# A change to a kernel

A Trainium2 kernel in Tile. Each change is traced through the code before it is run; then its result is given, and at the end why.

## The inputs

From the reference program:

~~~python
D_MODEL = 1024
BATCH = 1
SEQ = 2048
DEPTH = 1
HEAD_DIM = 64
MIX_WIDTH = D_MODEL
FOX_HEADS = (MIX_WIDTH // 2) // HEAD_DIM
SWA_Q_HEADS = (MIX_WIDTH // 2) // HEAD_DIM
SWA_KV_HEADS = 2
SWA_GROUP = SWA_Q_HEADS // SWA_KV_HEADS
WINDOW = 128
Q_BLOCK = 128
ROPE_THETA = 10000.0
RMS_EPS = 1e-6
FOX_W = FOX_HEADS * HEAD_DIM
SWA_W = SWA_Q_HEADS * HEAD_DIM
SWA_KV_W = SWA_KV_HEADS * HEAD_DIM
IN_SIZES = (FOX_W, FOX_W, FOX_W, FOX_HEADS, FOX_W, SWA_W, SWA_KV_W, SWA_KV_W, SWA_W)
IN_WIDTH = FOX_W * 4 + FOX_HEADS + SWA_W * 2 + SWA_KV_W * 2
N_META = 16
MIX_WIDTH_2 = D_MODEL
ATTN_WIDTH = MIX_WIDTH_2 // 2
HGRN_WIDTH = MIX_WIDTH_2 - ATTN_WIDTH
ATTN_HEADS = 8
ATTN_HEAD_DIM = ATTN_WIDTH // ATTN_HEADS
KV_RANK = 128
IDX_HEADS = 4
IDX_DIM = 64
TOPK_MAX = 256
HGRN_EXPAND = 128
HGRN_HEADS = HGRN_WIDTH // HGRN_EXPAND
HGRN_CHUNK = 64
REL_BUCKETS = 32
REL_MAX_DIST = 128
DN_ALPHA = (2 * DEPTH) ** 0.25
DN_BETA = (8 * DEPTH) ** -0.25
EPS = 1e-6
def setup_inputs(seed=0):
    out = dict(first_inputs(seed))
    for name, value in second_inputs(seed + 1).items():
        if name != "x":
            out[name + "_2"] = value
    return out
def setup_inputs(seed=0):
    import zlib
    import numpy as np
    out = dict(_drawn_inputs(seed))
    spreads = {}
    factors = {'sinks': 8.0,
     'meta_tokens_2': 6.66,
     'rel_bias_2': 8.0,
     'kv_norm_g_2': 8.0,
     'hgrn_norm_g_2': 2.851,
     'ln_b_2': 2.676}
    for name, (base, spread) in spreads.items():
        noise = np.random.default_rng([zlib.crc32(name.encode()), seed]).standard_normal(out[name].shape)
        drawn = base * np.exp(spread * noise) if base else spread * noise
        out[name] = __import__('jax').numpy.asarray(drawn.astype(out[name].dtype))
    for name, factor in factors.items():
        out[name] = (out[name] * factor).astype(out[name].dtype)
    return out
~~~

## The kernel

This version passes the check below. Parts that the changes do not touch are left out, as marked.

~~~python
import math
from statistics import NormalDist
from contextlib import ExitStack
import numpy as np
import concourse.bass as bass
import concourse.tile as tile
from concourse import mybir
from concourse._compat import with_exitstack
F32 = mybir.dt.float32
F32R = mybir.dt.float32r
BF = mybir.dt.bfloat16
F16 = mybir.dt.float16
# ... lines 13 to 16 left out
AX = mybir.AxisListType
PSUM = bass.MemoryType.PSUM
DRAM = bass.MemoryType.DRAM
S = 2048
D = 1024
KK = D // 128
NT = S // 128
NG = S // 512
NEG = -1.0e30
SHIFT = 8.0 * math.log(2.0)
STEPS = (2.0 ** 15, 2.0 ** 4, 2.0 ** -7)
NK = S + 16
TOPK = 256
LATE = -800
# ... lines 31 to 35 left out
VA, ZA, QB, KB_, VB, ZB = 1024, 1544, 2056, 2568, 2696, 2824
def halves(c, heads):
    return [(c + 64 * h + 32 * a, 32) for a in range(2) for h in heads]
BLK1 = [("v", 0, [(VA, 256), (VB, 64), (1536, 8)]), ("v", 1, [(VA + 256, 256), (VB + 64, 64)]),
        ("ka", 0, [(512, 256)]), ("qa", 0, [(0, 256)]), ("ka", 1, [(768, 256)]), ("qa", 1, [(256, 256)]),
        ("kb", 0, halves(KB_, range(2))), ("qb", 0, halves(QB, range(4))), ("qb", 1, halves(QB, range(4, 8))),
# ... lines 42 to 49 stand in the diff
WPOOL = (True, True)
OFF = 8000
AHEAD = 2
# ... lines 53 to 68 stand in the diff
QCOST = ((106, 440), (150, 140))
def ap(t, off, pat):
    return bass.AP(tensor=t.tensor, offset=t.offset + off, ap=[list(p) for p in pat])
def f32(t):
    return t.bitcast(F32)
# ... lines 74 to 78 left out
def weave(main, side, lo=0.0, hi=1.0):
    n, m, done = len(main), len(side), 0
    for i, f in enumerate(main):
        f()
        x = ((i + 1) / n - lo) / (hi - lo)
        while done < m and done < x * m:
            side[done]()
            done += 1
    for f in side[done:]:
        f()
def consts(K):
# ... lines 90 to 93 left out
    K.idf = p.tile([128, 128], F32, name="idf")
    nc.vector.tensor_scalar(K.idf, jp, 0.0, None, op0=ALU.is_equal)
    K.idb = p.tile([128, 128], BF, name="idb")
    nc.vector.tensor_scalar(K.idb, jp, 0.0, None, op0=ALU.is_equal)
    K.idh = p.tile([128, 128], F16, name="idh")
    nc.vector.tensor_scalar(K.idh, jp, 0.0, None, op0=ALU.is_equal)
    js = p.tile([128, 128], I32, name="js")
    nc.gpsimd.iota(js, pattern=[[1, 128]], base=-127, channel_multiplier=1)
    K.jr = p.tile([128, 128], F32R, name="jr")
    nc.vector.tensor_scalar(K.jr, js, 0.0, None, op0=ALU.is_equal)
    K.jb = p.tile([128, 128], BF, name="jb")
    nc.vector.tensor_scalar(K.jb, js, 0.0, None, op0=ALU.is_equal)
    K.mR2 = p.tile([128, 256], BF, name="mR2")
    nc.vector.tensor_scalar(K.mR2[:, :128], jp, 0.0, NEG, op0=ALU.is_le, op1=ALU.mult)
    nc.vector.tensor_scalar(K.mR2[:, 128:], jp, 0.0, NEG, op0=ALU.is_gt, op1=ALU.mult)
    K.mT2 = p.tile([128, 256], BF, name="mT2")
    nc.vector.tensor_scalar(K.mT2[:, :128], jp, 0.0, NEG, op0=ALU.is_lt, op1=ALU.mult)
    nc.vector.tensor_scalar(K.mT2[:, 128:], jp, 0.0, NEG, op0=ALU.is_ge, op1=ALU.mult)
    K.mR = K.mR2[:, 128:]
    K.mT = K.mT2[:, :128]
    K.ones = p.tile([128, 128], F32, name="ones")
    nc.vector.memset(K.ones, 1.0)
    K.oneb = p.tile([128, 128], BF, name="oneb")
    nc.vector.memset(K.oneb, 1.0)
    K.mhalf = p.tile([128, 16], F32, name="mhalf")
    nc.vector.memset(K.mhalf, -0.5)
    K.sc = p.tile([128, KK], F32, name="sc")
    for n in ("hs", "hinv", "xs", "xinv", "os", "oinv", "as_", "ainv", "ows", "owinv", "cs", "cinv", "gs", "ginv"):
        setattr(K, n, p.tile([128, 1], F32, name=n))
    for n in ("fq", "fk", "fc", "fci", "sq", "sk", "sc_", "sci", "dq", "dk", "dc", "dci"):
        setattr(K, n, p.tile([128, 2], F32, name=n))
    K.hn, K.xn, K.clim = (p.tile([128, 1], F32, name=n) for n in ("hn", "xn", "clim"))
    K.shift = p.tile([128, 1], F32, name="shift")
    nc.vector.memset(K.shift, SHIFT)
    K.xss = p.tile([128, NT], F32, name="xss")
    K.bnd = p.tile([128, 8], F32, name="bnd")
    nc.vector.memset(K.bnd, 0.0)
    K.zm = p.tile([128, 4], F32, name="zm")
    K.qs = p.tile([128, 2], F32, name="qs")
    K.qeps = p.tile([128, 4], F32, name="qeps")
    K.vinv = p.tile([128, 8], F32, name="vinv")
    K.vinvb = p.tile([128, 2], F32, name="vinvb")
    K.zrow = [p.tile([128, 4, 66], F16, name=f"zrow{i}") for i in range(2)]
# ... lines 137 to 143 left out
def pow2(K, pool, pp, am, s, inv, tag="y"):
    nc = K.nc
    a = pool.tile([128, 1], F32, name="p2a", tag="p2a")
    nc.vector.tensor_reduce(a, am, axis=AX.X, op=ALU.max)
# ... lines 148 to 158 left out
    K.nc.vector.tensor_reduce(out, x, axis=AX.X if len(x.shape) == 2 else AX.XY, op=ALU.max, apply_absolute_value=True)
# ... lines 160 to 167 left out
def norm_scale(K, pool, rn, f, s, lim=None):
# ... lines 169 to 178 left out
def sum_scale(K, pool, pp, am, s, inv, tag, names=""):
# ... lines 180 to 191 left out
def load_w(K, pool, pp, src, off, n, hinv, tag="pp", dst=None, names="", raws=None, cols=False):
# ... lines 193 to 200 left out
        jk = pool.tile([128, 2, n], BF, name="wjk", tag="wjk", bufs=1 if names else 2)
        nc.scalar.activation(jk, raw, AF.Square, accum_out=am[:, b:b + 1])
# ... lines 203 to 210 left out
        nc.vector.tensor_reduce(cm, pc, axis=AX.X, op=ALU.max)
# ... lines 212 to 217 left out
        hi = (dst or pool).tile([128, 2, n], F16, name="whi", tag="whi" + names, bufs=4 if names else K.wbufs)
        lo = (dst or pool).tile([128, 2, n], F16, name="wlo", tag="wlo" + names, bufs=4 if names else K.wbufs)
# ... lines 220 to 231 left out
def stream(K, pool, pp, blocks, tag="pp", nxt=None):
    todo = [b for b in blocks if not callable(b)]
    def load():
        if todo:
            b = todo.pop(0)
            return load_w(K, pool, pp, *b[:4], tag=tag, cols=b[5])
    if nxt:
        todo.pop(0)
    nxt = nxt or load()
    for b in blocks:
        if callable(b):
            b()
        else:
            cur, nxt = nxt, load()
            b[4](*cur)
def mm3_T(K, ps, w, c0, h):
    nc = K.nc
    hhi, hlo = h
    m = ps.shape[0]
    for kk in range(KK):
        whi, wlo = (x[:, kk % 2, c0:c0 + m] for x in w[kk // 2])
        nc.tensor.matmul(ps, lhsT=whi, rhs=hhi[:, kk, :], start=kk == 0, stop=False)
        nc.tensor.matmul(ps, lhsT=whi, rhs=hlo[:, kk, :], start=False, stop=False)
        nc.tensor.matmul(ps, lhsT=wlo, rhs=hhi[:, kk, :], start=False, stop=kk == KK - 1)
# ... lines 256 to 260 left out
        nc.tensor.matmul(ps, lhsT=hhi[:, kk, s], rhs=whi, start=kk == 0, stop=False)
        nc.tensor.matmul(ps, lhsT=hhi[:, kk, s], rhs=wlo, start=False, stop=False)
        nc.tensor.matmul(ps, lhsT=hlo[:, kk, s], rhs=whi, start=False, stop=kk == KK - 1)
def split2(K, hi, lo, src, scale=1.0):
    nc = K.nc
    nc.scalar.activation(hi, src, AF.Copy, scale=scale)
# ... lines 267 to 274 left out
    rows, m = p.shape
# ... lines 276 to 278 left out
def load_k(K, t, d, h, c0, m, o=0):
    C = d.shape[2]
    K.nc.sync.dma_start(t[:64, :, o:o + m], ap(d, h * 128 * C + c0, [[2 * C, 64], [0, 2], [1, m]]))
    K.nc.sync.dma_start(t[64:, 1, o:o + m], ap(d, h * 128 * C + C + c0, [[2 * C, 64], [1, m]]))
def load_q(K, t, d, h, c0, m=512):
    C = d.shape[2]
    K.nc.sync.dma_start(t[:64], ap(d, h * 128 * C + c0, [[2 * C, 64], [C, 2], [1, m]]))
    K.nc.sync.dma_start(t[64:, 1], ap(d, h * 128 * C + c0, [[2 * C, 64], [1, m]]))
def prologue(K, A, h):
    nc, tc = K.nc, K.tc
    with ExitStack() as s2:
        prw = s2.enter_context(tc.tile_pool(name="prw", bufs=1, reuse_waits="tile"))
        pre = s2.enter_context(tc.tile_pool(name="pre", bufs=2, reuse_waits="tile"))
        pa = s2.enter_context(tc.tile_pool(name="pa", bufs=1, space=PSUM, reuse_waits="tile"))
# ... lines 293 to 305 left out
                jk = pre.tile([128, D], BF, name="jk", bufs=1)
# ... lines 307 to 312 left out
        pm = pa.tile([128, 16], F32, name="pm")
# ... lines 314 to 353 left out
                pt = pa.tile([128, 512], F32, name="pt", bufs=4)
# ... lines 355 to 361 left out
def blocks1(K, A, h, sp, wp, er, ps, pso, fa, cum):
# ... lines 363 to 387 left out
                    p = ps.tile([128, 512], F32, name="pp")
# ... lines 389 to 391 left out
    def rotated(kind, c0, m):
        def f(w, inv, rn):
            q, k, c, ci = (x[:, c0:c0 + 1] for x in (K.sq, K.sk, K.sc_, K.sci))
            if kind == "kb":
                angles(K, A, sp)
                norm_scale(K, wp, rn, K.hn, k)
                nc.vector.tensor_copy(K.sk[:, 1:2], k)
                inv = times(K, wp, "inv8", inv, k)
            else:
                norm_scale(K, wp, rn, times(K, wp, "hn8", K.hn, 8.0), q)
# ... lines 402 to 410 stand in the diff
                    nc.vector.scalar_tensor_tensor(x, p[a], inv[:m], tb[0], op0=ALU.mult, op1=ALU.mult)
                    nc.vector.scalar_tensor_tensor(y, p[1 - a], inv[:m], tb[1], op0=ALU.mult, op1=ALU.mult)
# ... lines 413 to 416 left out
    def values(kind, c0, n):
        def f(w, inv, rn):
# ... lines 419 to 429 left out
            for t in range(NT):
                p = ps.tile([128, 512], F32, name="pp")[:, :n]
                mm3_R(K, p, w, h[t // 4], slice((t % 4) * 128, (t % 4) * 128 + 128))
                rows = slice(t * 128, (t + 1) * 128)
# ... lines 434 to 456 left out
    for kind, c0, cols in BLK1:
# ... lines 458 to 463 left out
def const_rows(K, d, nh, r0, pool, x, name):
    R, C = d.shape[1:]
# ... lines 466 to 487 left out
    chi, clo = (er.tile([128, KK], F16, name=f"c{n}", bufs=1) for n in ("hi", "lo"))
    nc.vector.tensor_scalar(chi, K.sc, K.gs, None, op0=ALU.mult)
    nc.vector.scalar_tensor_tensor(clo, K.sc, K.gs, chi, op0=ALU.mult, op1=ALU.subtract)
    def block(b):
        def f(w, inv, rn):
            p = ps.tile([128, 512], F32, name="pp")[:1, :256]
# ... lines 494 to 548 left out
def fox_gates(K, A, sp, pp, fa, cum, tag):
    nc, tc = K.nc, K.tc
    tmp = sp.tile([128, 4, 128], F32, name="fg", tag="ra", bufs=4)
    e, mn, lt, bf, of = tmp[:, 0], tmp[:, 1], tmp[:, 2], tmp[:, 3, :8], tmp[:, 3, 8:9]
# ... lines 553 to 566 left out
    nc.vector.tensor_tensor_scan(c, K.ones, row, 0.0, op0=ALU.mult, op1=ALU.add)
# ... lines 568 to 570 left out
    am = sp.tile([128, 2], F32, name="cma", tag="a1")
    absmax(K, am[:, 0:1], cum)
# ... lines 573 to 579 stand in the diff
        self.turn = 0
        self.on = {}
    def pick(self, what, n):
        d = self.done[what]
# ... lines 584 to 586 left out
    def weights(self, s, ci, dst=None):
        K = self.K
        nc = K.nc
        m, n = s.shape
        p = self.pp.tile([128, 512], F32, name="p32")[:m, :n]
        hi, lo = (x[:m, :n] for x in dst or [self.pp.tile([128, 512], F16, name=x) for x in ("phi", "plo")])
        nc.scalar.activation(p, s, AF.Exp, scale=ci[:m], bias=K.shift[:m])
        if self.pick("hi", n):
            nc.scalar.copy(hi, p)
        else:
            nc.vector.tensor_copy(hi, p)
        e = nc.gpsimd if self.pick("lo", n) else nc.vector
        e.tensor_tensor(lo, p, hi, op=ALU.subtract)
        return hi, lo
    def max_rows(self, mx, qa):
        K = self.K
        nc = K.nc
        z = K.zrow[self.turn]
        self.turn ^= 1
        a, b = STEPS[:2]
        t = self.sm.tile([128, 4], F32, name="t32")
# ... lines 608 to 614 stand in the diff
        return z
    def pv(self, o, hi, lo, v, first=False, last=False):
        nc = self.K.nc
        kw = dict(skip_group_check=True)
        nc.tensor.matmul(o, lhsT=hi, rhs=v[:, :65], start=first, stop=False, **kw)
        nc.tensor.matmul(o[:, 1:65], lhsT=hi, rhs=v[:, 65:129], start=False, stop=False, **kw)
        nc.tensor.matmul(o, lhsT=lo, rhs=v[:, :65], start=False, stop=last, **kw)
    def norm(self, po, inv, h, dst, add=None, key="on"):
# ... lines 623 to 630 left out
        if h % 2 == 0:
            self.on[key] = self.sm.tile([128, 4, 128], F32, name=key, tag=key)
        on = self.on[key]
# ... lines 634 to 637 left out
def o_rows(d, ld, g, c):
    return ap(d, g * 512 * ld + c, [[ld, 128], [128 * ld, 4], [1, 128]])
class Swa:
    def __init__(self, K, A, op, sm, ps1, pst, pso, at):
        self.K, self.op, self.sm, self.ps1, self.pst, self.pso, self.at = K, op, sm, ps1, pst, pso, at
        self.sk = sm.tile([128, 8], F32, name="sk", bufs=1)
        nc = K.nc
        nc.sync.dma_start(self.sk, ap(A["sinks"], 0, [[0, 128], [1, 8]]))
        self.sks = sm.tile([128, 8], F32, name="sks", bufs=1)
        for g in range(2):
            nc.vector.tensor_scalar(self.sks[:, 4 * g:4 * g + 4], self.sk[:, 4 * g:4 * g + 4], K.sc_[:, g:g + 1], None,
                                    op0=ALU.mult)
        nc.vector.tensor_scalar(self.sk, self.sk, SHIFT, None, op0=ALU.add)
        self.ci = sm.tile([128, 2], F32, name="sci16", bufs=1)
        nc.vector.tensor_scalar(self.ci, K.sci, STEPS[1], None, op0=ALU.mult)
        self.keys = {}
    def load(self, g, kv):
        K, op = self.K, self.op
        nc = K.nc
        c0 = 128 if g == 0 else 0
        kc = slice(g * 512 - 128 + c0, g * 512 + 512)
        KK2 = op.tile([128, 2, 640], F16, name="sK")
        load_k(K, KK2, K.d_kb, kv, kc.start, 640 - c0, c0)
        nc.sync.dma_start(KK2[64:66, 0, c0:], K.d_kc[0][:, :640 - c0])
        KA, KB = KK2[:, 0], KK2[:, 1]
# ... lines 663 to 666 left out
        K, op, sm = self.K, self.op, self.sm
# ... lines 668 to 670 left out
        KA = self.keys[g, h // 4][0]
        Q = op.tile([128, 2, 512], F16, name="sQ")
        load_q(K, Q, K.d_qb, h, g * 512)
        nc.sync.dma_start(Q[64:66, 0], K.d_qx[0, :2])
        QA, QB = Q[:, 0], Q[:, 1]
        mx = sm.tile([128, 4], F32, name="smx")
        es = sm.tile([128, 4, 1], F32, name="es")
        def score(s):
            k0 = 128 if g == 0 and s == 0 else s * 128
            w = 128 if g == 0 and s == 0 else 256
            p = self.ps1.tile([128, 512], F32, name="p1")
            nc.tensor.matmul(p[:, :w], lhsT=QA[:66, s * 128:s * 128 + 128], rhs=KA[:66, k0:k0 + w],
                             start=True, stop=True)
            jk = sm.tile([128, 256], BF, name="jk", bufs=1)
            nc.vector.tensor_tensor_reduce(jk[:, :w], p[:, :w], K.mR2[:, 256 - w:], 1.0, self.sks[:, h:h + 1],
                                           op0=ALU.add, op1=ALU.max, accum_out=mx[:, s:s + 1])
        def rows():
            z = self.at.max_rows(mx, QA)
            nc.vector.scalar_tensor_tensor(es[:, :, 0], z[:, :, 64], STEPS[0] / STEPS[1], z[:, :, 65], op0=ALU.mult,
                                           op1=ALU.add)
            nc.scalar.activation(es, es, AF.Exp, scale=self.ci[:, h // 4:h // 4 + 1], bias=self.sk[:, h:h + 1])
        return (QA, QB, es), [lambda s=s: score(s) for s in range(4)] + [rows]
    def main(self, g, h, ops):
        K, at = self.K, self.at
        nc = K.nc
        QA, QB, es = ops
        KA, KB, v = self.keys[g, h // 4]
# ... lines 698 to 703 left out
        po = []
# ... lines 705 to 707 left out
            p = self.pst.tile([128, 512], F32, name="pst")
# ... lines 709 to 723 left out
        def norm():
            at.norm(po[0], K.vinvb[:, h // 4:h // 4 + 1], h, o_rows(K.d_o, D, g, 512 + h // 2 * 128), add=es, key="son")
        return [lambda: block(0), lambda: block(1), norm]
def phase_first(K, A, sk):
    nc, tc = K.nc, K.tc
    K.wbufs, K.rbufs, K.wpool = 8, 4, WPOOL[0]
    with ExitStack() as st, ExitStack() as sr:
        left = lambda s_, n: s_.enter_context(tc.tile_pool(name=n, bufs=2, reuse_waits="tile"))
        right = lambda n, b=2: sr.enter_context(tc.tile_pool(name=n, bufs=b, side="right", reuse_waits="tile"))
        hp = st.enter_context(tc.tile_pool(name="h", bufs=1, reuse_waits="tile"))
        h = [tuple(hp.tile([128, KK, 512], F16, name=f"h{n}{g}") for n in ("hi", "lo")) for g in range(NG)]
        wp, er = left(st, "w"), left(st, "er")
        psp = lambda n, b: sr.enter_context(tc.tile_pool(name=n, bufs=b, space=PSUM, reuse_waits="tile"))
        ps = psp("pp", 2)
# ... lines 738 to 742 left out
        sp = left(s2, "s")
# ... lines 744 to 767 left out
            def score(s, u):
                last = u == g
                w = (s + 1) * 128 if last else 512
                p = ps1.tile([128, 512], F32, name="p1")
                nc.tensor.matmul(p[:, :w], lhsT=QA[:69, s * 128:s * 128 + 128], rhs=KA[:69, u * 512:u * 512 + w],
                                 start=True, stop=not last)
                if last:
                    nc.tensor.matmul(p[:, w - 128:w], lhsT=K.idb, rhs=K.mR, start=False, stop=True)
                nc.vector.tensor_reduce(mu[:, s, u:u + 1], p[:, :w], axis=AX.X, op=ALU.max)
            def rows():
                mx = sm.tile([128, 4], F32, name="mx")
                nc.vector.tensor_reduce(mx, mu, axis=AX.X, op=ALU.max)
                at.max_rows(mx, QA)
# ... lines 781 to 799 left out
            def norm():
                at.norm(po, K.vinv[:, h:h + 1], h, o_rows(K.d_o, D, g, h // 2 * 128), key=f"on{g % 2}")
# ... lines 802 to 828 left out
        ep = sk.enter_context(tc.tile_pool(name="early", bufs=1, reuse_waits="tile"))
        wsel = sk.enter_context(tc.tile_pool(name="wsel", bufs=1, reuse_waits="tile"))
        so = sk.enter_context(ExitStack())
        wp = so.enter_context(tc.tile_pool(name="ow", bufs=1, reuse_waits="tile"))
        os_ = so.enter_context(tc.tile_pool(name="os", bufs=1, reuse_waits="tile"))
# ... lines 834 to 889 left out
def wo_scale(K, pool, pp, src, tag):
    nc = K.nc
    am = pool.tile([128, 16], F32, name="woa", tag="woa", bufs=1)
    for k in range(16):
        raw = pool.tile([128, 2, 256], F32, name="wraw", tag="wraw", bufs=K.rbufs)
        nc.sync.dma_start(raw, ap(src, k * 64 * D, [[512, 128], [1, 512]]).rearrange("p (a n) -> p a n", a=2))
        jk = pool.tile([128, 2, 256], BF, name="wjk", tag="wjk", bufs=2)
        nc.scalar.activation(jk, raw, AF.Square, accum_out=am[:, k:k + 1])
    sum_scale(K, pool, pp, am, K.ows, K.owinv, tag)
# ... lines 899 to 1001 left out
def phase_proj2(K, A, E, finish):
    nc, tc = K.nc, K.tc
    K.wbufs, K.rbufs, K.wpool = 6, 4, WPOOL[1]
    with ExitStack() as st:
        hp = st.enter_context(tc.tile_pool(name="h2", bufs=1, side="right", reuse_waits="tile"))
        sp = st.enter_context(tc.tile_pool(name="s2", bufs=2, side="right", reuse_waits="tile"))
        ss = st.enter_context(ExitStack())
        s1 = ss.enter_context(tc.tile_pool(name="set1", bufs=2, side="right", reuse_waits="tile"))
        pst = st.enter_context(tc.tile_pool(name="pst2", bufs=2, space=PSUM, reuse_waits="tile"))
        ps = st.enter_context(tc.tile_pool(name="ps2", bufs=2, space=PSUM, reuse_waits="tile"))
        pt = st.enter_context(tc.tile_pool(name="pt2", bufs=2, space=PSUM, reuse_waits="tile"))
        psc = st.enter_context(tc.tile_pool(name="psc", bufs=2, space=PSUM, reuse_waits="tile"))
# ... lines 1014 to 1045 left out
        def latent(p, m, col, inv):
# ... lines 1047 to 1059 left out
            pb = pt.tile([128, 512], F32, name="pt0")[:, :m]
# ... lines 1061 to 1076 left out
            for t in range(tn):
                tt = slice(t * 128, t * 128 + tw)
                pv = ps.tile([128, 512], F32, name="pp")[:tw]
# ... lines 1080 to 1086 left out
                split2(K, v2[:tw, :, 1:65], v2[:tw, :, 65:129], pv.rearrange("p (h d) -> p h d", h=8), 2.0 ** -20)
                t0 = 0 if tw < 128 else col // 128 + t + 1
                nc.sync.dma_start(ap(K.d_vf2, t0 * 129, [[(NT + 1) * 129, 128], [128 * (NT + 1) * 129, 8], [1, 129]]), v2)
# ... lines 1090 to 1096 stand in the diff
            def f(w, inv, rn):
                if kind in ("qa", "fh", "qh"):
                    if kind == "qa":
                        q, k, c, ci = (x[:, c0 // 256:c0 // 256 + 1] for x in (K.dq, K.dk, K.dc, K.dci))
# ... lines 1101 to 1143 left out
                for t in range(NT):
# ... lines 1145 to 1147 left out
                    rows = slice(t * 128, t * 128 + 128)
# ... lines 1149 to 1151 left out
                    else:
# ... lines 1153 to 1156 left out
                        nc.sync.dma_start(K.d_z2[rows, z0:z0 + 256], e)
            return f
        index = Index(K, s1, psc, wi)
        idx(0)
# ... lines 1161 to 1167 stand in the diff
            index.load(g)
            for i in range(max(2, 4 * g), 4 * g + 4):
# ... lines 1170 to 1174 left out
        ss.close()
        gn = sp.tile([128, 128], F32, name="gnb", bufs=1)
        nc.sync.dma_start(gn, ap(A["hgrn_norm_g"], 0, [[0, 128], [1, 128]]))
# ... lines 1178 to 1188 stand in the diff
    def __init__(self, K, sc, psc, wi):
        self.K, self.sc, self.psc, self.wi = K, sc, psc, wi
        self.KI = sc.tile([128, S], F16, name="KI", bufs=1)
# ... lines 1192 to 1339 left out
    def __init__(self, K, A, pool):
        self.K = K
        nc = K.nc
        self.good = pool.tile([128, NT - 2], F32, name="good")
        self.zq = pool.tile([128, 3, NT - 2], F32, name="zq")
        nc.sync.dma_start(self.zq, A["zq"])
        self.rank = pool.tile([128, 1, 8], F32, name="rank")
        nc.gpsimd.iota(self.rank[:, 0], pattern=[[1, 8]], base=1, channel_multiplier=0,
                       allow_small_or_imprecise_dtypes=True)
# ... lines 1349 to 1497 left out
class Hgrn:
    def __init__(self, K, A, st, py):
        nc, tc = K.nc, K.tc
        self.K, self.py = K, py
        self.st = st = st.enter_context(ExitStack())
        self.cp = cp = st.enter_context(tc.tile_pool(name="hgc", bufs=1, side="right", reuse_waits="tile"))
        self.lp = st.enter_context(tc.tile_pool(name="hgl", bufs=1, side="right", reuse_waits="tile"))
        self.sp = st.enter_context(tc.tile_pool(name="hgs", bufs=1, side="right", reuse_waits="tile"))
        self.mk = cp.tile([128, 7, 64], I32, name="lmk")
        nc.sync.dma_start(self.mk, A["lvl"])
        self.state = cp.tile([128, 4, 128], F32, name="state")
# ... lines 1509 to 1547 left out
    def chunk(self, t):
# ... lines 1549 to 1604 left out
        for c in range(2):
            cs = slice(c * 128, c * 128 + 128)
            po = self.py.tile([128, 512], F32, name="y")
# ... lines 1608 to 1625 left out
def rel_rows(K, A, sp, pp, tag):
# ... lines 1627 to 1641 left out
    rows = sp.tile([8, 512], BF, name="rbb", tag="ehi")
    nc.vector.tensor_copy(rows, f32(hi))
# ... lines 1644 to 1650 stand in the diff
        pp = st.enter_context(tc.tile_pool(name="dsp", bufs=3, reuse_waits="tile"))
        sm = st.enter_context(tc.tile_pool(name="dss", bufs=2, reuse_waits="tile"))
        cp = st.enter_context(tc.tile_pool(name="dsc", bufs=1, side="right", reuse_waits="tile"))
        os_ = st.enter_context(tc.tile_pool(name="gs", bufs=1, side="right", reuse_waits="tile"))
        wp = st.enter_context(tc.tile_pool(name="gw", bufs=1, reuse_waits="tile"))
        ps1 = st.enter_context(tc.tile_pool(name="dsp1", bufs=2, space=PSUM, reuse_waits="tile"))
        pst = st.enter_context(tc.tile_pool(name="dspt", bufs=3, space=PSUM, reuse_waits="tile"))
        pso = st.enter_context(tc.tile_pool(name="dspo", bufs=1, space=PSUM, reuse_waits="tile"))
# ... lines 1659 to 1780 stand in the diff
            xp = st.enter_context(tc.tile_pool(name="dsx", bufs=1, side="right", reuse_waits="tile"))
        xp = None
        def out2(t, n):
            rows = slice(t * 128, (t + 1) * 128)
# ... lines 1785 to 1801 left out
        def out2_last(t, x1, on):
            rows = slice(t * 128, (t + 1) * 128)
# ... lines 1804 to 1811 left out
        def norm2(t, x1):
# ... lines 1813 to 1820 left out
            nc.vector.tensor_scalar(r1, r1, ainv, None, op0=ALU.mult)
            nc.vector.scalar_tensor_tensor(x1, x1, ag[:, 0:1], lg, op0=ALU.subtract, op1=ALU.mult)
# ... lines 1823 to 1848 stand in the diff
            if i == 0:
                with tc.high_priority(offset=-3000):
                    whi, wlo = load_wo(K, wp, A["w_out_2"], os_, "y")
# ... lines 1852 to 1857 left out
            while fill and fill[0][0] <= done:
                _, p, f = fill.pop(0)
# ... lines 1860 to 1867 left out
def build(tc, A, out):
    nc = tc.nc
    with ExitStack() as ctx:
# ... lines 1871 to 1874 left out
        for name, shape, dt in (
# ... lines 1876 to 1882 left out
                ("d_rb", [2, 8, 512], F32), ("d_rbb", [8, 512], BF), ("d_cs", [2, 128, S], F32), ("d_gg", [1, D], F32), ("d_a", [S, D], F32)):
            setattr(K, name, dp.tile(shape, dt, name=name))
        qp = ctx.enter_context(tc.tile_pool(name="quick", bufs=1))
# ... lines 1886 to 1892 stand in the diff
        bad = nc.values_load(K.quick.bad[0:1, 0:1], min_val=0, max_val=S)
        with tc.If(bad > 0):
            with ExitStack() as st:
# ... lines 1896 to 1902 stand in the diff
    def blocks(w, cols):
        return f(np.concatenate([np.concatenate([w[:, c:c + n] for c, n in b], axis=1).reshape(KK, 128, -1)
# ... lines 1905 to 1965 left out
~~~

## The check

Each version is built for the chip and then run in the instruction-level simulator with its race detector on. The run must end, and the outputs must be finite and agree with the reference within bounds. A version can fail by a data race, a semaphore race, a deadlock, NaN or inf, wrong values, a read of memory that it has not written, or a refusal by the build. The simulator fills memory that was never written with NaN and refuses most reads of bytes that still belong to an earlier tile. Tile gives a tile its slot at its first write; tiles of one tag take their slots in the order in which the code first writes them, while other ready work may be reordered; a deadlock over slots is found when the kernel is built. The race detector takes semaphore waits and drains, with what follows from them, as order. Queue order serves between TensorE's matmuls and transposes, except in the row-tile case below; on another engine it does not order a compute instruction's write after an earlier compute instruction's read, whatever the distance. It also counts as data races, when nothing orders them, two engines on one PSUM bank and 32-partition quadrant, reads included; two matmuls from different row tiles of one tiling mode into one bank and quadrant; and two Pool instructions in which different Q7 cores both read or both write the same 16 partitions, the cores being counted from each operand's start partition. A wait on an engine's compute instruction covers its earlier compute instructions. Most reads of SBUF or PSUM bytes last written under another tensor's name are refused, padding included.

## Change 1, to the kernel above

~~~diff
--- before.py
+++ after.py
@@ -42,8 +42,9 @@
         ("z", 0, [(ZA, 256)]), ("z", 1, [(ZA + 256, 256)]), ("z", 2, [(ZB, 256)]), ("z", 3, [(ZB + 256, 256)])]
 SEL2 = [("kc", [(896, 68), (512, 128)]), ("qi", [(640, 256)])]
 BLK2 = [("fh", [(1988, 256)]), ("fh", [(2244, 256)]), ("gh", [(3012, 256)]), ("gh", [(3268, 256)]),
-        ("ga", [(964, 256)]), ("ga", [(1220, 256)]), ("qh", [(1476, 256)]), ("qh", [(1732, 256)]),
-        ("qa", [(0, 256)]), ("qa", [(256, 256)]), ("ih", [(2500, 256)]), ("ih", [(2756, 256)])]
+        ("qa", [(0, 256)]), ("qa", [(256, 256)]), ("qh", [(1476, 256)]), ("qh", [(1732, 256)]),
+        ("ga", [(964, 256)]), ("ga", [(1220, 256)]), ("ih", [(2500, 256)]), ("ih", [(2756, 256)])]
+UNITS = (3, 3, 3, 3, 2, 2)
 PST = 2
 EARLY = 40
 COUNT = ((106, 250), (95, 60))
@@ -53,16 +54,16 @@
 MODPE = (1, 4)
 XAT = 6
 HP = 1000
-CH = [2, 20, 56, 92, 128, 164, 200, 236]
-O2 = [40 + 16 * t for t in range(4)] + [112 + 20 * t for t in range(4)] + [220 + 24 * t for t in range(4)] + [318]
+CH = [113, 135, 160, 185, 210, 235, 262, 290]
+O2 = [140, 148, 166, 174, 192, 200, 216, 224] + [240 + 20 * t for t in range(4)] + [318]
 WV = ((0.0, 0.3), (0.0, 0.5))
 MH = 1
 NP = 2
-PC, PO, NA, Z2 = -200, -1500, 5, 1
+PC, PO, Z2 = -200, -1500, 1
 ACAP, DCAP = 9, 12
 LEVELS = (1, 2, 4, 8, 16, 32, 64)
 BATCHES = [(2, 3, 4, 5, 6, 7), (8, 9), (10, 11, 12), (13, 14, 15)]
-QUICK = [(2, 3, 4, 5, 6, 7, 8, 9), (10, 11, 12), (13, 14, 15)]
+QUICK = [(2, 3, 4, 5, 6, 7, 8), (9, 10, 11, 12), (13, 14, 15)]
 PROBES = 8
 AIM = 252.5
 TINY = 1e-30
@@ -402,9 +403,16 @@
                 score_scale(K, q, k, c, ci)
                 inv = times(K, wp, "inv8", inv, 0.125, q)
             for g in range(NG):
-                p = [ps.tile([128, 512], F32, name="pp")[:m] for _ in range(2)]
-                for a in range(2):
-                    mm3_T(K, p[a], w, a * m, h[g])
+                if m == 64:
+                    pb = ps.tile([128, 512], F32, name="pp")
+                    mm3_T(K, pb, w, 0, h[g])
+                    z = sp.tile([128, 512], F32, name="ra", tag="ra", bufs=4)[:m]
+                    nc.scalar.copy(z, pb[m:])
+                    p = [pb[:m], z]
+                else:
+                    p = [ps.tile([128, 512], F32, name="pp")[:m] for _ in range(2)]
+                    for a in range(2):
+                        mm3_T(K, p[a], w, a * m, h[g])
                 tb = [table(g, a)[:m] for a in range(2)]
                 for a in range(2):
                     x, y = (sp.tile([128, 512], F32, name="ra", tag="ra", bufs=4)[:m] for _ in range(2))
@@ -573,7 +581,8 @@
     pow2(K, sp, pp, am[:, 0:1], K.clim, am[:, 1:2], tag)
     nc.vector.tensor_scalar(K.clim, K.clim, 2.0 ** 14, None, op0=ALU.mult)
 class Att:
-    def __init__(self, K, pp, sm, pm, hi, lo):
+    def __init__(self, K, pp, sm, pm, hi, lo, tag="p1"):
+        self.tag = tag
         self.K, self.pp, self.sm, self.pm = K, pp, sm, pm
         self.share = {"hi": hi, "lo": lo}
         self.done = {"hi": [0.0, 0.0], "lo": [0.0, 0.0]}
@@ -608,7 +617,7 @@
         nc.vector.tensor_scalar(z[:, :, 64], mx, -1.0 / a, None, op0=ALU.mult)
         nc.vector.tensor_scalar(t, mx, -1.0 / b, None, op0=ALU.mult)
         nc.vector.scalar_tensor_tensor(z[:, :, 65], z[:, :, 64], -a / b, t, op0=ALU.mult, op1=ALU.add)
-        p = self.pm.tile([128, 512], F32, name="p1")
+        p = self.pm.tile([128, 512], F32, name=self.tag)
         for s in range(4):
             nc.tensor.matmul(p[:66, s * 128:s * 128 + 128], lhsT=z[:, s], rhs=K.idh, start=True, stop=True)
         nc.scalar.copy(qa[64:66], p[64:66])
@@ -1090,7 +1099,7 @@
         rings = []
         def bank():
             if not rings:
-                rings.extend([(pst, "st")] * EARLY + [(pst, "st"), (ps, "pp"), (psc, "psc")] * 100)
+                rings.extend([(pst, "st")] * EARLY + [(pst, "st"), (ps, "pp")] * 100)
             pool, tag = rings.pop(0)
             return pool.tile([128, 512], F32, name=tag, tag=tag)
         def set2(kind, c0):
@@ -1161,7 +1170,6 @@
         idx(1)
         finish(ps, "pp")
         wp = st.enter_context(tc.tile_pool(name="w2", bufs=2, reuse_waits="tile"))
-        tk = st.enter_context(tc.tile_pool(name="tk", bufs=1, reuse_waits="tile"))
         for g in range(NG):
             if g > 1:
                 idx(g)
@@ -1178,11 +1186,22 @@
         absmax(K, bd[:, 1:2], gn)
         nc.vector.tensor_scalar(bd[:, 1:2], bd[:, 1:2], 11.5, None, op0=ALU.mult)
         blocks = [(*w2_of(A, cols), K.xinv, set2(kind, cols[0][0]), kind in ("ga", "gh")) for kind, cols in BLK2]
-        stream(K, wp, pst, [*blocks[:4], lambda: wo_scale(K, wp, pst, A["w_out_2"], "st"), *blocks[4:10], lambda: rel_rows(K, A, sp, pt, "pt0"), *blocks[10:]], "st")
-        K.quick.run(tk, QUICK[0], 0)
-        K.quick.run(tk, QUICK[1], LATE)
-        tk2 = st.enter_context(tc.tile_pool(name="tk2", bufs=1, side="right", reuse_waits="tile"))
-        K.quick.run(tk2, QUICK[2], LATE)
+        tk = st.enter_context(ExitStack())
+        units = []
+        def selection():
+            t1 = tk.enter_context(tc.tile_pool(name="tk", bufs=1, reuse_waits="tile"))
+            K.quick.run(t1, QUICK[0], 0)
+            K.quick.run(t1, QUICK[1], 0)
+            t2 = tk.enter_context(tc.tile_pool(name="tk2", bufs=1, side="right", reuse_waits="tile"))
+            K.quick.run(t2, QUICK[2], LATE)
+            tk.close()
+            units.extend(early_units(K, st, (psc, "psc"), (pt, "pt0"), (psc, "psc")))
+        def some(n):
+            for _ in range(n):
+                units.pop(0)()
+        late = [x for b, n in zip(blocks[6:], UNITS) for x in (b, lambda n=n: some(n))]
+        stream(K, wp, pst, [*blocks[:4], lambda: wo_scale(K, wp, pst, A["w_out_2"], "st"), *blocks[4:6],
+                            lambda: rel_rows(K, A, sp, pt, "pt0"), selection, *late], "st")
         with tc.high_priority(offset=-300):
             prod_scale(K, sp, pt, bd[:, :2], K.zm, K.as_, K.ainv, "pt0")
 class Index:
@@ -1644,7 +1663,147 @@
     nc.sync.dma_start(K.d_rbb, rows)
     nc.sync.dma_start(K.d_rb[0], f32(hi))
     nc.sync.dma_start(K.d_rb[1], f32(lo))
-def phase_dsa(K, A, out):
+def attention2(K, at, op, sm, cp, wm, ps1, pst, pso, ng):
+    nc = K.nc
+    jr, jb = K.jr, K.jb
+    def masks(g):
+        mk = []
+        for s in range(4):
+            i = 4 * g + s
+            m = cp.tile([128, 128 * (i + 1)], BF, name=f"mk{g % 2}{s}")
+            if i < 2:
+                if i:
+                    nc.vector.memset(m[:, :128], 0.0)
+                nc.vector.tensor_copy(m[:, i * 128:], K.mR)
+            else:
+                nc.sync.dma_start(m, K.d_mask[i * 128:(i + 1) * 128, :128 * (i + 1)])
+            mk.append(m)
+        return mk
+    def prepare(g, h, mk):
+        n = (g + 1) * 512
+        Q = op.tile([128, 2, 512], F16, name="QA")
+        load_q(K, Q, K.d_q2, h, g * 512)
+        nc.sync.dma_start(Q[64:66, 0], K.d_qx[0, :2])
+        QA, QB = Q[:, 0], Q[:, 1]
+        KK2 = op.tile([128, 2, 16 + 512 * ng], F16, name="KA")
+        v = op.tile([128, 4 * ng + 1, 129], F16, name="v")
+        load_k(K, KK2, K.d_k2, h, 0, n + 16)
+        nc.sync.dma_start(KK2[64:66, 0, :n + 16], K.d_kc[0][:, :n + 16])
+        KA, KB = KK2[:, 0], KK2[:, 1]
+        nc.sync.dma_start(v[:, :4 * g + 5], K.d_vf2[h][:, :4 * g + 5])
+        bT = op.tile([128, 2, 384], F32R, name="bT")
+        bTb = op.tile([128, 256], BF, name="bTb")
+        nc.sync.dma_start(f32(bT), ap(K.d_rb, h * 512, [[1, 128], [8 * 512, 2], [1, 384]]))
+        nc.sync.dma_start(bTb, ap(K.d_rbb, h * 512, [[1, 128], [1, 256]]))
+        bM = None
+        if g == 0:
+            bM = op.tile([128, 2, 256], F32R, name="bM")
+            bMb = op.tile([128, 128], BF, name="bMb")
+            nc.sync.dma_start(f32(bM), ap(K.d_rb, h * 512 + 16, [[1, 128], [8 * 512, 2], [1, 256]]))
+            nc.sync.dma_start(bMb, ap(K.d_rbb, h * 512 + 16, [[1, 128], [1, 128]]))
+        mu = sm.tile([128, 4, 5], F32, name="mu", tag="mu" if g else "mu0")[:, :, :g + 2]
+        def score(s, u):
+            i = 4 * g + s
+            w = (s + 1) * 128 if u == g else 512
+            p = ps1[0].tile([128, 512], F32, name=ps1[1])
+            near = [(j, 0 if j == i else 128) for j in (i - 1, i) if j >= 0 and j // 4 == u]
+            nc.tensor.matmul(p[:, :w], lhsT=QA[:66, s * 128:s * 128 + 128], rhs=KA[:66, 16 + u * 512:16 + u * 512 + w],
+                             start=True, stop=not near)
+            for x, (j, b) in enumerate(near):
+                nc.tensor.matmul(p[:, (j % 4) * 128:(j % 4) * 128 + 128], lhsT=bTb[:, b:b + 128], rhs=jb,
+                                 start=False, stop=x == len(near) - 1)
+            jk = sm.tile([128, 512], BF, name="jk", bufs=1)
+            nc.vector.tensor_tensor_reduce(jk[:, :w], p[:, :w], mk[s][:, u * 512:u * 512 + w], 1.0, 3.0 * NEG,
+                                           op0=ALU.add, op1=ALU.max, accum_out=mu[:, s, u:u + 1])
+        def meta():
+            p = ps1[0].tile([128, 512], F32, name=ps1[1])
+            for s in range(4):
+                nc.tensor.matmul(p[:, s * 16:s * 16 + 16], lhsT=QA[:66, s * 128:s * 128 + 128],
+                                 rhs=KA[:66, :16], start=s == 0, stop=False, skip_group_check=True)
+            if g == 0:
+                nc.tensor.matmul(p[:, :16], lhsT=bMb, rhs=jb[:, :16], start=False, stop=True,
+                                 skip_group_check=True)
+            nc.vector.tensor_reduce(mu[:, :, g + 1:g + 2], p[:, :64].rearrange("p (t m) -> p t m", t=4), axis=AX.X,
+                                    op=ALU.max)
+        def rows():
+            mx = sm.tile([128, 4], F32, name="mx")
+            nc.vector.tensor_reduce(mx, mu, axis=AX.X, op=ALU.max)
+            at.max_rows(mx, QA)
+        steps = [meta] + [lambda s=s, u=u: score(s, u) for s in range(4) for u in range(g + 1)] + [rows]
+        return (KA, KB, QA, QB, v, bT, bM), steps
+    def main(g, h, ops, mk):
+        KA, KB, QA, QB, v, bT, bM = ops
+        n = (g + 1) * 512
+        po = pso[0].tile([128, 512], F32, name=pso[1])[:, :260].rearrange("p (s d) -> p s d", s=4)
+        def meta():
+            p = pst[0].tile([128, 512], F32, name=pst[1])
+            nc.tensor.matmul(p, lhsT=KA[:66, :128], rhs=QA[:66], start=True, stop=False)
+            nc.tensor.matmul(p, lhsT=KB[:, :128], rhs=QB, start=False, stop=g > 0)
+            if g == 0:
+                for a in range(2):
+                    nc.tensor.matmul(p[:, :256], lhsT=jr, rhs=bM[:, a], start=False, stop=a == 1)
+            hi, lo = wm
+            at.weights(p[:16], K.dci[:, h // 4:h // 4 + 1], (hi, lo))
+            for s in range(4):
+                c = slice(s * 128, s * 128 + 128)
+                at.pv(po[:, s], hi[:, c], lo[:, c], v[:, 0], first=s == 0)
+        def block(j):
+            s0 = max(0, j - 4 * g)
+            c0 = s0 * 128
+            ks = slice(16 + j * 128, 16 + (j + 1) * 128)
+            p = pst[0].tile([128, 512], F32, name=pst[1])
+            nc.tensor.matmul(p[:, c0:], lhsT=KA[:66, ks], rhs=QA[:66, c0:], start=True, stop=False)
+            nc.tensor.matmul(p[:, c0:], lhsT=KB[:, ks], rhs=QB[:, c0:], start=False, stop=False)
+            if j >= 4 * g - 1:
+                b0 = max(0, min(256, (j - 4 * g) * 128))
+                d0 = 4 * g * 128 + b0 - j * 128
+                for a in range(2):
+                    if d0 < 0:
+                        nc.tensor.matmul(p[:, 384:], lhsT=jr, rhs=bT[:, a, :128], start=False, stop=False)
+                    else:
+                        nc.tensor.matmul(p[:, b0:b0 + 256], lhsT=jr, rhs=bT[:, a, d0:d0 + 256], start=False, stop=False)
+            for s in range(s0, 4):
+                nc.tensor.matmul(p[:, s * 128:s * 128 + 128], lhsT=mk[s][:, j * 128:(j + 1) * 128], rhs=K.idb, start=False, stop=s == 3)
+            hi, lo = at.weights(p[:, c0:], K.dci[:, h // 4:h // 4 + 1])
+            for s in range(s0, 4):
+                c = slice((s - s0) * 128, (s - s0) * 128 + 128)
+                at.pv(po[:, s], hi[:, c], lo[:, c], v[:, j + 1], last=j == 4 * g + s)
+        def norm():
+            pc = sm.tile([128, 4, 65], F32, name="pc", bufs=1)
+            nc.scalar.copy(pc, po)
+            at.norm(pc, K.vinv[:, h:h + 1], h, o_rows(K.d_a, D, g, h // 2 * 128), key="on")
+        return [meta] + [lambda j=j: block(j) for j in range(4 * g + 4)] + [norm]
+    return masks, prepare, main
+def early_units(K, sk, ps1, pst, pso):
+    nc, tc = K.nc, K.tc
+    left = lambda n, b: sk.enter_context(tc.tile_pool(name=n, bufs=b, reuse_waits="tile"))
+    pp, sm, wp = left("esp", 3), left("ess", 2), left("esw", 1)
+    op = sk.enter_context(tc.tile_pool(name="eso", bufs=2, side="right", reuse_waits="tile"))
+    wm = zero_tiles(K, wp)
+    at = Att(K, pp, sm, ps1[0], 1.0, 0.9, ps1[1])
+    masks, prepare, main = attention2(K, at, op, sm, wp, wm, ps1, pst, pso, 2)
+    steps = [(g, h) for g in range(2) for h in range(8)]
+    mks = [masks(g) for g in range(2)]
+    ready = []
+    def unit(i):
+        g, h = steps[i]
+        if not i:
+            x, side = prepare(g, h, mks[g])
+            ready.append(x)
+            weave(side, [])
+        side = []
+        if i + 1 < len(steps):
+            g1, h1 = steps[i + 1]
+            x, side = prepare(g1, h1, mks[g1])
+            ready.append(x)
+        weave(main(g, h, ready.pop(0), mks[g]), side, *WV[1])
+    return [lambda i=i: unit(i) for i in range(len(steps))]
+def zero_tiles(K, pool):
+    wm = [pool.tile([128, 512], F16, name=f"wm{x}") for x in ("hi", "lo")]
+    for x in wm:
+        K.nc.gpsimd.memset(x, 0.0)
+    return wm
+def phase_dsa(K, A, out, g0):
     nc, tc = K.nc, K.tc
     with ExitStack() as st:
         op = st.enter_context(tc.tile_pool(name="dso", bufs=2, reuse_waits="tile"))
@@ -1659,122 +1818,11 @@
         py = st.enter_context(tc.tile_pool(name="dspy", bufs=2, space=PSUM, reuse_waits="tile"))
         at = Att(K, pp, sm, ps1, 1.0, 0.9)
         hg = Hgrn(K, A, st, py)
-        jr, jb = K.jr, K.jb
-        wm = [wp.tile([128, 512], F16, name=f"wm{x}") for x in ("hi", "lo")]
-        for x in wm:
-            nc.gpsimd.memset(x, 0.0)
+        masks, prepare, main = attention2(K, at, op, sm, cp, zero_tiles(K, wp), (ps1, "p1"), (pst, "pst"), (pso, "po"), NG)
         lg = os_.tile([128, D], F32, name="lg")
         lb = wp.tile([128, D], F32, name="lbb")
         nc.sync.dma_start(lg, ap(A["ln_g"], 0, [[0, 128], [1, D]]))
         nc.sync.dma_start(lb, ap(A["ln_b"], 0, [[0, 128], [1, D]]))
-        def masks(g):
-            mk = []
-            for s in range(4):
-                i = 4 * g + s
-                m = cp.tile([128, 128 * (i % 8 + 9)], BF, name=f"mk{s}", tag=f"mk{g % 2}{s}")[:, :128 * (i + 1)]
-                if i < 2:
-                    if i:
-                        nc.vector.memset(m[:, :128], 0.0)
-                    nc.vector.tensor_copy(m[:, i * 128:], K.mR)
-                else:
-                    nc.sync.dma_start(m, K.d_mask[i * 128:(i + 1) * 128, :128 * (i + 1)])
-                mk.append(m)
-            return mk
-        def prepare(g, h, mk):
-            n = (g + 1) * 512
-            x = "0" if g == 0 and h % 2 == 0 else ""
-            Q = op.tile([128, 2, 512], F16, name="QA", tag="QA" + x)
-            load_q(K, Q, K.d_q2, h, g * 512)
-            nc.sync.dma_start(Q[64:66, 0], K.d_qx[0, :2])
-            QA, QB = Q[:, 0], Q[:, 1]
-            KK2 = op.tile([128, 2, 528 if x else NK], F16, name="KA", tag="KA" + x)
-            v = op.tile([128, 5 if x else NT + 1, 129], F16, name="v", tag="v" + x)
-            load_k(K, KK2, K.d_k2, h, 0, n + 16)
-            nc.sync.dma_start(KK2[64:66, 0, :n + 16], K.d_kc[0][:, :n + 16])
-            KA, KB = KK2[:, 0], KK2[:, 1]
-            nc.sync.dma_start(v[:, :4 * g + 5], K.d_vf2[h][:, :4 * g + 5])
-            bT = op.tile([128, 2, 384], F32R, name="bT")
-            bTb = op.tile([128, 256], BF, name="bTb")
-            nc.sync.dma_start(f32(bT), ap(K.d_rb, h * 512, [[1, 128], [8 * 512, 2], [1, 384]]))
-            nc.sync.dma_start(bTb, ap(K.d_rbb, h * 512, [[1, 128], [1, 256]]))
-            bM = None
-            if g == 0:
-                bM = op.tile([128, 2, 256], F32R, name="bM")
-                bMb = op.tile([128, 128], BF, name="bMb")
-                nc.sync.dma_start(f32(bM), ap(K.d_rb, h * 512 + 16, [[1, 128], [8 * 512, 2], [1, 256]]))
-                nc.sync.dma_start(bMb, ap(K.d_rbb, h * 512 + 16, [[1, 128], [1, 128]]))
-            mu = sm.tile([128, 4, 5], F32, name="mu", tag="mu" if g else "mu0")[:, :, :g + 2]
-            def score(s, u):
-                i = 4 * g + s
-                w = (s + 1) * 128 if u == g else 512
-                p = ps1.tile([128, 512], F32, name="p1")
-                near = [(j, 0 if j == i else 128) for j in (i - 1, i) if j >= 0 and j // 4 == u]
-                nc.tensor.matmul(p[:, :w], lhsT=QA[:66, s * 128:s * 128 + 128], rhs=KA[:66, 16 + u * 512:16 + u * 512 + w],
-                                 start=True, stop=not near)
-                for x, (j, b) in enumerate(near):
-                    nc.tensor.matmul(p[:, (j % 4) * 128:(j % 4) * 128 + 128], lhsT=bTb[:, b:b + 128], rhs=jb,
-                                     start=False, stop=x == len(near) - 1)
-                jk = sm.tile([128, 512], BF, name="jk", bufs=1)
-                nc.vector.tensor_tensor_reduce(jk[:, :w], p[:, :w], mk[s][:, u * 512:u * 512 + w], 1.0, 3.0 * NEG,
-                                               op0=ALU.add, op1=ALU.max, accum_out=mu[:, s, u:u + 1])
-            def meta():
-                p = ps1.tile([128, 512], F32, name="p1")
-                for s in range(4):
-                    nc.tensor.matmul(p[:, s * 16:s * 16 + 16], lhsT=QA[:66, s * 128:s * 128 + 128],
-                                     rhs=KA[:66, :16], start=s == 0, stop=False, skip_group_check=True)
-                if g == 0:
-                    nc.tensor.matmul(p[:, :16], lhsT=bMb, rhs=jb[:, :16], start=False, stop=True,
-                                     skip_group_check=True)
-                nc.vector.tensor_reduce(mu[:, :, g + 1:g + 2], p[:, :64].rearrange("p (t m) -> p t m", t=4), axis=AX.X,
-                                        op=ALU.max)
-            def rows():
-                mx = sm.tile([128, 4], F32, name="mx")
-                nc.vector.tensor_reduce(mx, mu, axis=AX.X, op=ALU.max)
-                at.max_rows(mx, QA)
-            steps = [meta] + [lambda s=s, u=u: score(s, u) for s in range(4) for u in range(g + 1)] + [rows]
-            return (KA, KB, QA, QB, v, bT, bM), steps
-        def main(g, h, ops, mk):
-            KA, KB, QA, QB, v, bT, bM = ops
-            n = (g + 1) * 512
-            po = pso.tile([128, 4, 65], F32, name="po")
-            def meta():
-                p = pst.tile([128, 512], F32, name="pst")
-                nc.tensor.matmul(p, lhsT=KA[:66, :128], rhs=QA[:66], start=True, stop=False)
-                nc.tensor.matmul(p, lhsT=KB[:, :128], rhs=QB, start=False, stop=g > 0)
-                if g == 0:
-                    for a in range(2):
-                        nc.tensor.matmul(p[:, :256], lhsT=jr, rhs=bM[:, a], start=False, stop=a == 1)
-                hi, lo = wm
-                at.weights(p[:16], K.dci[:, h // 4:h // 4 + 1], (hi, lo))
-                for s in range(4):
-                    c = slice(s * 128, s * 128 + 128)
-                    at.pv(po[:, s], hi[:, c], lo[:, c], v[:, 0], first=s == 0)
-            def block(j):
-                s0 = max(0, j - 4 * g)
-                c0 = s0 * 128
-                ks = slice(16 + j * 128, 16 + (j + 1) * 128)
-                p = pst.tile([128, 512], F32, name="pst")
-                nc.tensor.matmul(p[:, c0:], lhsT=KA[:66, ks], rhs=QA[:66, c0:], start=True, stop=False)
-                nc.tensor.matmul(p[:, c0:], lhsT=KB[:, ks], rhs=QB[:, c0:], start=False, stop=False)
-                if j >= 4 * g - 1:
-                    b0 = max(0, min(256, (j - 4 * g) * 128))
-                    d0 = 4 * g * 128 + b0 - j * 128
-                    for a in range(2):
-                        if d0 < 0:
-                            nc.tensor.matmul(p[:, 384:], lhsT=jr, rhs=bT[:, a, :128], start=False, stop=False)
-                        else:
-                            nc.tensor.matmul(p[:, b0:b0 + 256], lhsT=jr, rhs=bT[:, a, d0:d0 + 256], start=False, stop=False)
-                for s in range(s0, 4):
-                    nc.tensor.matmul(p[:, s * 128:s * 128 + 128], lhsT=mk[s][:, j * 128:(j + 1) * 128], rhs=K.idb, start=False, stop=s == 3)
-                hi, lo = at.weights(p[:, c0:], K.dci[:, h // 4:h // 4 + 1])
-                for s in range(s0, 4):
-                    c = slice((s - s0) * 128, (s - s0) * 128 + 128)
-                    at.pv(po[:, s], hi[:, c], lo[:, c], v[:, j + 1], last=j == 4 * g + s)
-            def norm():
-                pc = sm.tile([128, 4, 65], F32, name="pc", bufs=1)
-                nc.scalar.copy(pc, po)
-                at.norm(pc, K.vinv[:, h:h + 1], h, o_rows(K.d_a, D, g, h // 2 * 128), key="on")
-            return [meta] + [lambda j=j: block(j) for j in range(4 * g + 4)] + [norm]
         def close_hg():
             nonlocal xp
             hg.st.close()
@@ -1823,26 +1871,26 @@
             nc.vector.scalar_tensor_tensor(x1, x1, r1, lb, op0=ALU.mult, op1=ALU.add)
             nc.sync.dma_start(out[t * 128:(t + 1) * 128], x1)
         xl = {}
-        steps = [(g, h) for g in range(NG) for h in range(8)]
+        steps = [(g, h) for g in range(g0, NG) for h in range(8)]
         fill = [(CH[t], PC, lambda t=t: hg.chunk(t)) for t in range(NT // 2)]
         fill += [(O2[t], PO, lambda t=t: norm2(t, out2(t, 4))) for t in range(12)]
         fill += [(O2[12] - 0.5, 0, close_hg)]
         fill += [(O2[12], PO, lambda t=t: xl.update({t: out2(t, 3)})) for t in range(12, 12 + NP)]
         fill.sort(key=lambda f: f[0])
-        mks = {g: masks(g) for g in range(2)}
+        mks = {g: masks(g) for g in range(g0, g0 + 2)}
         ready = []
         for gh in steps[:2]:
             x, side = prepare(*gh, mks[gh[0]])
             ready.append(x)
             weave(side, [])
         hg.chunk(-1)
-        done = 0
+        done = sum(8 * (4 * g + 5) for g in range(g0))
         for i, (g, h) in enumerate(steps):
-            if len(ready) < 2 + (i < NA) and i + len(ready) < len(steps):
+            if len(ready) < 2 and i + len(ready) < len(steps):
                 g1, h1 = steps[i + len(ready)]
                 x, side = prepare(g1, h1, mks[g1])
                 ready.append(x)
-            if h == MH and 0 < g < 3:
+            if h == MH and g0 < g < 3:
                 mks[g + 1] = masks(g + 1)
             weave(main(g, h, ready.pop(0), mks[g]), side, *WV[1])
             side = []
@@ -1886,7 +1934,7 @@
         K.quick = Quick(K, A, qp)
         with ExitStack() as sk:
             phase_proj2(K, A, *phase_first(K, A, sk))
-        phase_dsa(K, A, out)
+        phase_dsa(K, A, out, 2)
         with ExitStack() as st:
             gp = st.enter_context(tc.tile_pool(name="gp", bufs=1, space=PSUM))
             K.quick.count(qp, gp)
@@ -1896,7 +1944,7 @@
                 tk = st.enter_context(tc.tile_pool(name="tkg", bufs=1))
                 for b in BATCHES:
                     select(K, tk, b, BATCHES, 0)
-            phase_dsa(K, A, out)
+            phase_dsa(K, A, out, 0)
 def layout(i):
     f = lambda a: np.ascontiguousarray(a)
     w_in = f(i["w_in"][0])
~~~

### Trace

1. Hunks in order.
- `BLK2`: "qa" moves to indices 4, 5 and "ga" to 8, 9; new `UNITS`.
- `CH`, `O2`, `QUICK` retuned; `NA` removed.
- `rotated`: for `m == 64`, one PSUM tile `pb` (tag "pp"), a ScalarE copy to `z` (tag "ra", 4 slots).
- `Att`: the PSUM tile name in `max_rows` becomes a parameter.
- `bank()`: "psc" leaves the ring.
- `tk` pool moves into `selection`; early units are interleaved with `blocks[6:]`.
- `attention2`, `early_units`, `zero_tiles` are new; the inner copies in `phase_dsa` are removed; `po` is a 260-column view of a full bank.
- `phase_dsa(g0)`: first call 2, fallback call 0.

2. `rotated`, values. For "kb", `halves(KB_, range(2))` gives columns a=0 (h0, h1), then a=1, 32 each: 128 columns, m = 64. `mm3_T(K, pb, w, 0, ...)` takes `m = ps.shape[0]` = 128, so partitions 0-63 hold half 0 and 64-127 hold half 1. `nc.scalar.copy(z, pb[m:])` reads PSUM, which ScalarE may do, from partition 64, and writes partitions 0-63. Then `p[1] = z` and `tb` both start at partition 0, so the two SBUF inputs share a quadrant.

3. Bank collision on `pb`? ScalarE reads quadrants 2, 3; VectorE reads `pb[:64]`, quadrants 0, 1. The Trainium skill, "PSUM — Partial Sum Buffer", states that different quadrants of one bank may be accessed together. Both reads follow the matmul group as data dependencies of one tile.

4. Slots of "ra" (bufs=4), one trip of g. First writes: z, x0, y0, x1, y1. z is read by `y0` (`p[1 - a]`, a=0) and `x1` (`p[a]`, a=1). Slots: z 1, x0 2, y0 3, x1 4; y1 needs a free one. z is released after x1 is written, which needs no fifth slot, and x0/y0 are consumed in the lines after them. Next trip: z' waits for one more of these five to be released. No cycle among these five. The body of `table` is left out, so its tag is not counted.

5. PSUM banks in `phase_proj2`: pools unchanged, 4 × 2 = 8 banks provided each keeps one tag. Early units use names "psc" and "pt0", both existing tags, with `[128, 512]` F32 tiles of 2048 bytes. `Att(..., ps1[1])` passes "psc" to `max_rows`, so no "p1" tag appears in `psc`. Total stays 8.

6. Deadlock on "psc" (2 slots), shared by `po`, score tiles and the `max_rows` tile? Unit 0: `weave(side, [])` runs meta, four scores, rows for (0,0); each tile is released by its reduce or copy. Then `weave(main, side, 0.0, 0.5)`: `main` has 6 steps for g=0; `po` is first written in meta and held until `nc.scalar.copy(pc, po)`. Side steps cycle through the other slot. With x = (i+1)/6/0.5, all side steps are traced by i=2. Each score tile's reader needs `mk`, `jk` and `mu`, none of which waits on `po`. Middle unit 8 (g=1, 10 steps) and last unit 15 (empty side) behave alike. The next `po` is first written after the previous norm is traced. "pt0": each `p` is released by the Exp activation. `bank()` no longer takes "psc", so no projection holds that slot.

7. SBUF tags with bufs=2 ("QA", "KA", "v", "bT", "mu0"): unit i uses one set while i+1 is loaded; `ready` never exceeds 2. Set i+2 is prepared in unit i+1, after unit i's readers are traced. `bM` at unit 7: prepare (1,0) allocates none. `KK2` width 16 + 512·2 = 1040 = n + 16 for g=1; `v` depth 9 = 4·1 + 5. Both fit exactly.

8. Counts. `sum(UNITS)` = 16 = `len(steps)`; `blocks[6:]` has 6 entries, matching the zip. `stream` prefetches only non-callables, so order holds; `units` is filled by `selection` before the first `some`.

9. Producers before early reads. `d_q2`, `K.dci`: the "qa" blocks 4, 5 (`K.dc, K.dci` column `c0 // 256`) precede `selection`. `d_rb`, `d_rbb`: `rel_rows` precedes it. `d_k2`, `d_vf2`: written by `latent`, in the `idx` part before `ss.close()` by the printed layout. `d_mask` rows for i = 2..7: `QUICK[0]` covers 2-8 and is traced before `masks`. The batches together still cover 2-15. `K.vinv` in this phase is written in lines left out. `d_a` rows g=0,1 are raw normalised outputs; `K.as_` from `prod_scale` is not named in `attention2`.

10. `K.zrow` shared across `Att` objects: the same two tiles, columns 64, 65 rewritten then read by matmul; tile dependencies order these, and the first phase has ended its use in trace order.

11. Pool stack. `t1` (left, above `wp`) and `t2` (right, above `sp`) are closed by `tk.close()` before "esp", "ess", "esw", "eso" open on `st`; last-in-first-out holds on each side. New space per partition: esp 3 × (2048 + 1024 + 1024) = 12288; esw: wm 2048, masks 256 × (1+…+8) = 9216; eso 2 × (2048 + 4160 + 2322 + 3072 + 512 + 2048 + 256) = 28836; ess about 6.6 KiB. About 58 KiB, replacing the closed `tk` pools. `h2` is 64 KiB if shaped as `h`; the full total cannot be formed, since the `early`, `wsel`, `s2` contents are left out.

12. `masks` tiles by name. Call with g0=2: names mk00-03 (i = 8-11), mk10-13 (i = 12-15), both built up front; `g0 < g < 3` is never true. Call with g0=0: masks(0), masks(1), then at g=1, h=1 masks(2) reuses "mk0s", at g=2 masks(3) reuses "mk1s". Tags are sized to the largest tile, 128·(i+1) for i = 8..15, the old `i % 8 + 9`. Readers of g=0 masks are all traced before step (1,1).

13. `fill` for g0=2. `done` starts at 8·5 + 8·9 = 112, ends g=2 at 216 and g=3 at 352. `out2(t)` needs `d_a` and hgrn chunk t // 2: t=0,1 at 140, 148 after chunk 0 (113); t=2,3 at 166, 174 after 135; t=4,5 after 160; t=6,7 at 216, 224 after 185; t=8..11 at 240-300 after g=2 (216) and chunks 4, 5 (210, 235). Chunk 7 at 290 precedes `close_hg` at 317.5. For g0=0: g=0 ends at 40, g=1 at 112, so every O2 is later than its attention group. The lines that advance `done` are left out; 352 exceeds the largest key 318.

14. Removed "0" tags and `NA`: `ready` now holds at most 2 against `dso` bufs=2. At i=0 two are ready; at i=1 one remains and step 2 is prepared after main(0) is traced, so its slot frees. Step 2's side runs inside main(1), before main(2).

15. `po` flags: `first=s == 0` clears the bank's bits once; s = 1..3 overwrite on clear bits in disjoint columns 65s. The view `[:, :260]` gives the same offsets. All score matmuls start at partition 0, so no row-tile pair arises.

16. Weighing. No printed line leads to a certain fault. The riskiest new access is `po` sharing "psc" with the score tiles, closed by the release of each score tile without dependence on `po` and by the removal of "psc" from `rings`. Remaining risks, in order: SBUF space for the early pools (refusal), the fifth "ra" tile against the unseen `table` (deadlock). The forecast is a pass.

Verdict before the run: it passes the check (chance of passing: 66 in 100).

### Result

The version produced NaN or inf.

~~~text
NonfiniteError: the PE array's copy of I-33306's weights has 684 nonfinite elements, 4.1748046875%
~~~

## Trying a fix

The message counts 684 nonfinite elements in one weight load, 684/16384 = 4.17 percent of a 128 by 128 array; it names no tile, and `hi` or `lo` in `pv` likely fits. In `phase_dsa` the priming loop leaves `side` holding the steps of `steps[1]`, already run by `weave(side, [])`. Formerly `2 + (i < NA)` made step 0 prepare a third head and overwrite `side`. With `len(ready) < 2` nothing is prepared at `i` = 0, so `weave(main(...), side, ...)` runs those steps again. `QA[64:66]` already subtracts the maxima, so `mu` comes out near 0 and `max_rows` overwrites the rows with about 0. The next `main` exponentiates unshifted scores: above about 5.5, plus `SHIFT`, F16 overflows. A repair must empty `side` before the loop; `early_units` already does so.

~~~diff
--- before.py
+++ after.py
@@ -1884,4 +1884,5 @@
             ready.append(x)
             weave(side, [])
+        side = []
         hg.chunk(-1)
         done = sum(8 * (4 * g + 5) for g in range(g0))
~~~

With `side` empty, step 0 runs only its own `main`, and the second head keeps the maxima written by its single `rows`. The next head is prepared at `i` = 1, in the slots that the first head frees. The line adds no tile and no instruction, and serves the fallback call too. What remains is a second fault behind the first, in later steps or output rows; the run had already built and reached this load, so a pass is likely. Chance of passing: 87 in 100.

The patched version passed the check.

The pass confirms that the stale `side` was the fault, and no second one showed behind it; the patched version was not run on a chip. The patch cures: the steps of `steps[1]` are emitted once, and neither order nor an overlap of the change is given up. The "must" of the try was too strict: leaving the steps of `steps[1]` out of the priming loop's `weave(side, [])`, so that step 0 alone runs them, would also emit them once. That the second `mu` comes out near 0 rests on `d_kc` and `d_qx`, which are filled in lines left out, and the size of the scores is not printed, so the way from the second run to the F16 overflow is inferred. The pass does not test each hunk alone, and that `hi` or `lo` held the nonfinite elements stays likely.

## Why change 1 failed

The rule comes from the code: a `side` list may run only once, because its last step overwrites an operand of its own matmuls, the rows `qa[64:66]` that the scores read through `QA[:66]`.

Before the change `2 + (i < NA)` was 3 at i=0, so `prepare` replaced `side` before `weave` could use it. That protection was a by-product of preparing a head further ahead, and it went with `NA`.

The repeated instructions are emitted at build time, so a chip would lose the maximum too (not run).

The trace in hindsight. Step 14 visited the removed `NA` but counted only `ready` against the slots: "At i=0 two are ready; at i=1 one remains and step 2 is prepared". It never asked what `side` holds when the `if` is skipped.

The printed code shows it. `x, side = prepare(*gh, mks[gh[0]])` is the last printed assignment of `side` before the loop, and the only printed `side = []` in the failing `phase_dsa` stands after the first `weave(main(...), side, ...)`. The new `unit` in `early_units` does reset `side = []` after `weave(side, [])`; the contrast was visible. Step 10 looked at `max_rows` for ordering and left out that it also rewrites `qa[64:66]`.

Step 16's "No printed line leads to a certain fault" is false. Step 13's "every O2 is later than its attention group" is false for `O2[12]`: its key 318 comes before g=3 ends at 352. That entry calls `out2(t, 3)`, whose body is left out, and it stands unchanged in the patched version, which passed. The two risks ranked in step 16, SBUF space and the "ra" slots, also stand unchanged there and did not fail.

To carry over. When a change alters the condition under which a software-pipelined loop prepares its next step, run trip 0 by hand and write down what every carried variable, such as the list of deferred steps, holds when the branch is skipped. Check whether a second run of those steps reads an operand that the first run overwrote.
